# A change to a kernel

A Trainium2 kernel in Tile. Each change is traced through the code before it is run; then its result is given, and at the end why.

## The inputs

From the reference program:

~~~python
D_MODEL = 1024
BATCH = 1
SEQ = 2048
DEPTH = 1
GRID_W = 64
CTX_LEN = 256
N_DIR = 2
CONV_W = 4
EPS = 1e-6
D_MIX = D_MODEL
D_FF = 4 * D_MODEL
GDN_HD = 64
GDN_WIDTH = 3 * D_MODEL // 8
GDN_HEADS = GDN_WIDTH // GDN_HD
GDN_CHUNK = 64
LRU_WIDTH = D_MODEL // 4
LRU_BLOCKS = 4
LRU_BW = LRU_WIDTH // LRU_BLOCKS
LRU_C = 8.0
RWKV_WIDTH = D_MIX - GDN_WIDTH - LRU_WIDTH
RWKV_HD = 64
RWKV_HEADS = RWKV_WIDTH // RWKV_HD
RWKV_DECAY_RANK = 64
RWKV_A_RANK = 64
RWKV_G_RANK = 128
RWKV_GN_EPS = 6.4e-4
RWKV_SIZES = (RWKV_WIDTH, RWKV_WIDTH, RWKV_WIDTH, N_DIR * RWKV_DECAY_RANK, N_DIR * RWKV_A_RANK, RWKV_G_RANK)
RWKV_IN = sum(RWKV_SIZES)
IN_SIZES = (3 * GDN_WIDTH, GDN_WIDTH, N_DIR * GDN_HEADS, N_DIR * GDN_HEADS, LRU_WIDTH, LRU_WIDTH, RWKV_IN)
D_IN = sum(IN_SIZES)
kernel_name = "hybrid_gdn_rglru_rwkv7_prefix_dit"
F32 = jnp.float32
_first_inputs = setup_inputs
_narrow_inputs = setup_inputs
~~~

The reference program's inputs, by name, type and shape:

~~~text
x: float32 [1, 2048, 1024]
c: float32 [1, 1024]
ctx: float32 [1, 256, 1024]
c_ctx: float32 [1024]
ada_w: float32 [1, 1024, 6144]
ada_b: float32 [1, 6144]
norm_mix_pre: float32 [1, 1024]
norm_mix_post: float32 [1, 1024]
norm_ffn_pre: float32 [1, 1024]
norm_ffn_post: float32 [1, 1024]
w_in: float32 [1, 1024, 3608]
gdn_conv: float32 [1, 4, 1152]
gdn_a_log: float32 [1, 2, 6]
gdn_dt_bias: float32 [1, 2, 6]
gdn_norm: float32 [1, 64]
lru_conv: float32 [1, 4, 256]
lru_conv_b: float32 [1, 256]
lru_wa: float32 [1, 2, 4, 64, 64]
lru_ba: float32 [1, 2, 256]
lru_wx: float32 [1, 2, 4, 64, 64]
lru_bx: float32 [1, 2, 256]
lru_lambda: float32 [1, 2, 256]
rwkv_mu: float32 [1, 1536]
rwkv_w0: float32 [1, 2, 384]
rwkv_w_up: float32 [1, 2, 64, 384]
rwkv_a0: float32 [1, 2, 384]
rwkv_a_up: float32 [1, 2, 64, 384]
rwkv_g_up: float32 [1, 128, 384]
rwkv_k_k: float32 [1, 384]
rwkv_k_a: float32 [1, 384]
rwkv_r_k: float32 [1, 6, 64]
rwkv_gn_w: float32 [1, 384]
rwkv_gn_b: float32 [1, 384]
w_out: float32 [1, 1024, 1024]
ffn_up: float32 [1, 1024, 4096]
ffn_down: float32 [1, 4096, 1024]
~~~

## The kernel

This version passes the check below. Parts that the changes do not touch are left out, as marked.

~~~python
from contextlib import ExitStack
from itertools import chain, zip_longest
import concourse.bass as bass
import concourse.tile as tile
from concourse import mybir
F32 = mybir.dt.float32
F32R = mybir.dt.float32r
AF = mybir.ActivationFunctionType
ALU = mybir.AluOpType
PSUM = bass.MemoryType.PSUM
DRAM = bass.MemoryType.DRAM
ADD, SUB, MUL = ALU.add, ALU.subtract, ALU.mult
D = 1024
KD = 8
SEQ = 2048
CTX = 256
T = SEQ + CTX
NP = 9
PW = 260
# ... lines 20 to 27 left out
NCH = T // 64
# ... lines 29 to 58 left out
class K:
    def __init__(self, tc, d, es):
        self.tc, self.nc, self.d = tc, tc.nc, d
        nc = self.nc
        self.V, self.A, self.G, self.PE, self.S = nc.vector, nc.scalar, nc.gpsimd, nc.tensor, nc.sync
        self.const = es.enter_context(tc.tile_pool(name="const", bufs=1))
        self.cols = {}
        self.tables = self.section = None
        self.inside = []
        c = self.const
        self.ident = c.tile([128, 128], F32, name="ident")
        self.G.memset(self.ident, 0.0)
        self.G.affine_select(self.ident, self.ident, pattern=[[-1, 128]], compare_op=ALU.not_equal,
                             fill=1.0, base=0, channel_multiplier=1)
        self.ones2 = c.tile([128, 128], F32, name="ones2")
        self.G.memset(self.ones2, 0.0)
        self.G.memset(self.ones2[0:64, 0:64], 1.0)
        self.G.memset(self.ones2[64:128, 64:128], 1.0)
        self.ones = c.tile([128, 128], F32, name="ones")
        self.G.memset(self.ones, 1.0)
        self.flip = c.tile([128, 128], F32, name="flip")
        self.G.memset(self.flip, 0.0)
        for h in (slice(0, 64), slice(64, 128)):
            self.G.affine_select(self.flip[h, h], self.flip[h, h], pattern=[[1, 64]], compare_op=ALU.not_equal,
                                 fill=1.0, base=-63, channel_multiplier=1)
        self.params()
# ... lines 85 to 90 left out
    def act(self, out, in_, f, scale=1.0, bias=None, acc=None):
        kw = {}
        if bias is not None:
            kw["bias"] = self.col(bias)[0:out.shape[0]] if isinstance(bias, float) else bias
        if acc is not None:
            kw["accum_out"] = acc
        r = self.A.activation(out=out, in_=in_, func=f, scale=scale, **kw)
        if f in TABLED and self.section is not None:
            self.after(r.ins, self.section)
            self.inside.append(r.ins)
        return r
# ... lines 102 to 104 left out
    def table(self, name):
        if name == self.tables:
            return
        r = self.A.preload_act_table_set(name).ins
        for i in self.inside:
            self.after(r, i)
        self.tables, self.section, self.inside = name, r, []
    def tt(self, e, out, a, b, op):
        return e.tensor_tensor(out=out, in0=a, in1=b, op=op)
# ... lines 114 to 117 left out
    def stt(self, out, a, s, b, op0, op1):
        return self.V.scalar_tensor_tensor(out=out, in0=a, scalar=s, in1=b, op0=op0, op1=op1)
    def mm(self, out, l, r, start=True, stop=True):
        self.last = self.PE.matmul(out, l, r, start=start, stop=stop).ins
    def params(self):
        d, S, tc = self.d, self.S, self.tc
# ... lines 124 to 127 left out
        self.pc = {}
        with tc.tile_pool(name="par", bufs=1) as p, tc.tile_pool(name="parp", bufs=2, space=PSUM) as pp:
            for nm, rows in (("A", rowsA), ("B", rowsB)):
                n = sum(r for _, r in rows) + (1 if nm == "B" else 0)
                raw = p.tile([128, 128], F32, name=f"raw{nm}")
# ... lines 133 to 135 left out
                for k, r in rows:
                    src = d[k]
# ... lines 138 to 151 left out
def ada_load(k, wp, j, hf):
    w = wp.tile([128, KD, 512], F32, name="adawt")
    c0 = j * D + hf * 512
    k.S.dma_start(out=w, in_=k.d["ada_w"][0, :, c0:c0 + 512].rearrange("(k p) f -> p k f", p=128))
# ... lines 156 to 158 left out
    for kk in range(1, KD):
# ... lines 160 to 163 left out
def ada_first(k):
# ... lines 165 to 167 left out
    for j, nm in enumerate(("c", "c_ctx")):
        k.act(th[:, j], k.pc[nm], AF.Tanh, scale=0.5)
        k.ts(k.V, th[:, j], th[:, j], 0.5, MUL, 0.5, ADD)
        k.tt(k.V, k.cs[:, j], th[:, j], k.pc[nm], MUL)
    k.sc = c.tile([128, 2, KD], F32, name="sc")
    k.sh = c.tile([128, 2, KD], F32, name="sh")
    with tc.tile_pool(name="adaw", bufs=3) as wp, tc.tile_pool(name="adaa", bufs=2) as p, \
            tc.tile_pool(name="adap", bufs=2, space=PSUM) as pp:
        for j, o in ((1, k.sc), (0, k.sh)):
            a = [p.tile([128, D], F32, name=f"adaacc{i}") for i in range(2)]
            for hf in range(2):
                w = ada_load(k, wp, j, hf)
                f = slice(512 * hf, 512 * hf + 512)
                ada_sum(k, a[0][:, f], w, k.cs[:, 0])
                for kk in range(KD):
                    t = a[1][:, f] if kk == 0 else p.tile([128, 512], F32, name="adat", bufs=3)
                    k.act(t, w[:, kk, :], AF.Copy, scale=k.cs[:, 1, kk:kk + 1])
                    if kk > 0:
                        k.tt(k.G, a[1][:, f], a[1][:, f], t, ADD)
            for i in range(2):
                ps = pp.tile([128, KD], F32, name="adaps")
                ada_col(k, ps, a[i])
                k.tt(k.V, o[:, i], ps, k.pc["ada_b"][:, 8 * j:8 * j + 8], ADD)
    for i in range(2):
        k.stt(k.sc[:, i], k.sc[:, i], 1.0, k.pc["norm_mix_pre"], ADD, MUL)
def ada_rest(k, p, wp, pp):
    d, V = k.d, k.V
    mc = p.tile([128, 2, KD], F32, name="mc")
    for i, (j, gain, dst) in enumerate(((4, None, None), (3, None, None), (2, "norm_mix_post", "gp2"),
# ... lines 197 to 201 left out
        if i < 2:
            ps = pp.tile([128, 512], F32, name="adarps", tag="sm")
            ada_col(k, ps, acc)
            k.tt(V, mc[:, i], ps[:, 0:KD], k.pc["ada_b"][:, 8 * j:8 * j + 8], ADD)
            if i == 0:
                k.stt(mc[:, 0], mc[:, 0], 1.0, k.pc["norm_ffn_pre"], ADD, MUL)
            else:
                k.S.dma_start(out=d["modc"], in_=mc)
        else:
            br = p.tile([128, D], F32, name="br")
            gr = p.tile([128, D], F32, name="gr")
            k.S.dma_start(out=br, in_=d["ada_b"][0:1, j * D:(j + 1) * D].to_broadcast([128, D]))
            k.S.dma_start(out=gr, in_=d[gain][0:1, :].to_broadcast([128, D]))
            for hf in range(2):
                s = slice(512 * hf, 512 * hf + 512)
                ps = pp.tile([128, 512], F32, name="adarps", tag="sm")
                k.mm(ps, k.ones, acc[:, s])
                k.tt(V, br[:, s], ps, br[:, s], ADD)
                k.tt(V, br[:, s], br[:, s], gr[:, s], MUL)
            k.S.dma_start(out=d[dst], in_=br)
class NormT:
    def __init__(self, k, es, tag, bufs=2):
        self.k = k
        tc = k.tc
        self.x = es.enter_context(tc.tile_pool(name=tag + "x", bufs=bufs + 1))
        self.w = es.enter_context(tc.tile_pool(name=tag + "w", bufs=bufs))
        self.ps = es.enter_context(tc.tile_pool(name=tag + "p", bufs=4, space=PSUM))
    def rstd(self, out, ss, n, eps):
        k = self.k
        k.table("natural_log_exp_and_others")
        k.act(out, ss, AF.Ln, scale=1.0 / n, bias=eps)
        k.act(out, out, AF.Exp, scale=-0.5)
    def piece(self, xt, sc, sh):
        k = self.k
        xs = []
        for i in range(2):
# ... lines 238 to 244 left out
            xs.append(x)
        h = self.w.tile([128, KD, 256], F32, name="nh")
        for q in range(4):
            ps = self.ps.tile([128, 2, 256], F32, name="nps")
            for a in range(2):
                for i in range(2):
                    kk = 2 * q + a
                    k.PE.transpose(ps[:, a, 128 * i:128 * i + 128], xs[i][:, 128 * kk:128 * kk + 128], k.ident)
            for a in range(2):
                kk = 2 * q + a
                if a == 0:
                    k.act(h[:, kk, :], ps[:, a, :], AF.Identity, scale=sc[:, kk:kk + 1], bias=sh[:, kk:kk + 1])
                else:
                    k.ts(k.V, h[:, kk, :], ps[:, a, :], sc[:, kk:kk + 1], MUL, sh[:, kk:kk + 1], ADD)
        return h
    def split(self, h):
        k = self.k
        hi = self.w.tile([128, KD, 256], F32R, name="nhi")
        lo = self.w.tile([128, KD, 256], F32R, name="nlo")
        k.V.tensor_copy(hi, h)
        k.tt(k.G, lo, h, hi, SUB)
        return hi, lo
def make_h(k, es):
    d, tc = k.d, k.tc
    if True:
        nt = NormT(k, es, "mh")
        z = es.enter_context(tc.tile_pool(name="mhz", bufs=1))
        zf = z.tile([128, KD, 4], F32, name="zf")
        k.G.memset(zf, 0.0)
        k.S.dma_start(out=d["ht"][:, :, 0:2], in_=zf[:, :, 0:2])
        k.S.dma_start(out=d["ht"][:, :, 258:261], in_=zf[:, :, 0:3])
        k.S.dma_start(out=d["ht"][:, :, 2309:2312], in_=zf[:, :, 0:3])
        for p in (1, 2, 0, 7, 8, 3, 6, 4, 5):
            xt = []
            for i in range(2):
                t = nt.x.tile([128, D], F32, name="mhx")
                src = d["ctx"][0, 128 * i:128 * i + 128, :] if p == 0 else \
                    d["x"][0, 256 * (p - 1) + 128 * i:256 * (p - 1) + 128 * i + 128, :]
                k.S.dma_start(out=t, in_=src)
                xt.append(t)
            j = 1 if p == 0 else 0
            h = nt.piece(xt, k.sc[:, j], k.sh[:, j])
# ... lines 287 to 293 stand in the diff
        self.hp = es.enter_context(tc.tile_pool(name=tag + "h", bufs=hb))
        self.pp = es.enter_context(tc.tile_pool(name=tag + "p", bufs=psb, space=PSUM))
        self.nw = 0
    def weight(self, i, c0, m):
        k = self.k
        raw = self.raw.tile([128, KD, 128], F32, name="wraw", tag="raw")
        k.S.dma_start(out=raw[:, :, 0:m], in_=k.d["w_in"][0, :, c0:c0 + m].rearrange("(k p) f -> p k f", p=128))
        hi = self.w.tile([128, KD, m], F32R, name=f"whi{i}")
        lo = self.w.tile([128, KD, m], F32R, name=f"wlo{i}")
        k.A.copy(hi, raw[:, :, 0:m])
        k.tt(k.V if i % 2 == 0 else k.G, lo, raw[:, :, 0:m], hi, SUB)
# ... lines 305 to 309 left out
    def passes(self, sets):
        self.weights(sets[0])
        ahead = self.load(0)
        for s, cols in enumerate(sets):
            more = sets[s + 1] if s + 1 < len(sets) else ()
            for i in range(len(sets[s - 1]) if s else len(cols), len(cols)):
                self.weight(i, *cols[i])
            for p in range(NP):
                h = ahead
                if p + 1 < NP or more:
                    ahead = self.load((p + 1) % NP)
                self.coming = more if p + 1 == NP else ()
                yield s, p, h
    def load(self, p):
        k = self.k
        out = []
# ... lines 326 to 337 stand in the diff
        ps = self.pp.tile([128, 512], F32, name="proj")
# ... lines 339 to 347 stand in the diff
        if f < len(self.coming):
            self.weight(f, *self.coming[f])
        return ps
    def feat(self, f, h, a=0, b=PW):
        return drain(self.parts(f, h, a, b))
def drain(parts):
    while True:
        try:
            next(parts)
        except StopIteration as e:
            return e.value
def rsq(k, out, ps, scale, eps):
    k.act(out, ps, AF.Ln, scale=scale, bias=eps)
    k.act(out, out, AF.Exp, scale=-0.5)
def to_rows(k, pool, work, dst, src, tags=("rows0", "rows1")):
    n = [work.tile([128, 4, 192], F32, name=f"rows{i}", tag=tags[i], bufs=1) for i in range(2)]
    for c2 in range(2):
        ps = pool.tile([128, 2, 192], F32, name="nps", tag="sm")
        for cc in range(2):
            c = 2 * c2 + cc
            for pr in range(3):
                for par in range(2):
                    h, o = HALF[par], HALF[1 - par]
                    k.mm(ps[o, cc, 64 * pr:64 * pr + 64], src(h, pr, c), k.ident[h, h])
        (k.A.copy if c2 == 0 else k.V.tensor_copy)(n[0][:, 2 * c2:2 * c2 + 2, :], ps)
    for c2 in range(2):
        ps = pool.tile([128, 2, 192], F32, name="nps", tag="sm")
        k.mm(ps, k.flip, n[0][:, 2 * c2:2 * c2 + 2, :])
        (k.V.tensor_copy if c2 == 0 else k.A.copy)(n[1][:, 2 * c2:2 * c2 + 2, :], ps)
    for i in range(2):
        for to in dst(i):
            k.S.dma_start(out=to, in_=n[i])
def gdn_features(k, es):
# ... lines 381 to 392 stand in the diff
        for a, b in ((0, 2), (2, 3)):
            ps = sm.tile([128, 2, 256], F32, name="gssq", tag="sm")
            for j in range(a, b):
                k.mm(ps[:, j - a, :], k.ones2, sq[:, j, :])
            k.act(sq[:, a:b, :], ps[:, 0:b - a, :], AF.Ln, scale=scale, bias=scale * 1e-6)
        k.act(sq, sq, AF.Exp, scale=-0.5)
        k.tt(V, y, y, sq, MUL)
        yr = w.tile([128, 3, 256], F32, name="gyr", bufs=1)
        V.tensor_copy(c4(yr), c4(y)[:, :, :, ::-1])
        for dd, v in enumerate((y, yr)):
            for j in range(3):
                k.S.dma_start(out=d["kq"][dd, :, 4 * p:4 * p + 4, s, j, :],
# ... lines 405 to 409 left out
    before = None
    tiles = lambda c: [(c + 128 * j, 128) for j in range(3)]
    for s, p, h in pj.passes([tiles(GW) + [(C_BA, 24)], tiles(0), tiles(2 * GW)]):
        y = w.tile([128, 3, 256], F32, name="gy")
        f0 = (3, 0, 6)[s]
        for j in range(3):
            ps = yield from pj.parts(j, h)
            k.act(y[:, j, :], ps[:, 0:256], AF.Copy, scale=cw[:, f0 + j:f0 + j + 1])
            for tap in range(1, 4):
                k.stt(y[:, j, :], ps[:, tap:tap + 256], cw[:, 9 * tap + f0 + j:9 * tap + f0 + j + 1], y[:, j, :], MUL, ADD)
            yield
        if s == 0:
            ps = yield from pj.parts(3, h, 2, 258)
# ... lines 423 to 425 left out
        if before:
            yield from normed(*before)
            before = None
        if s == 1 and p > 0:
            next(gt, None)
        k.table("silu_and_others")
        k.act(y, y, AF.Silu)
        if s < 2:
            sq = w.tile([128, 3, 256], F32, name="gsq", bufs=1)
# ... lines 435 to 439 left out
def lru_features(k, es):
    d, tc, V, A, G = k.d, k.tc, k.V, k.A, k.G
    rec = Lru(k, es)
    with ExitStack() as e2:
        pj = Proj(k, e2, "z")
# ... lines 445 to 447 left out
        for s, p, h in pj.passes(sets):
            for i, (c, _) in enumerate(sets[s]):
# ... lines 450 to 452 left out
                ps = yield from pj.parts(i, h, 2, 258)
                if c < C_LX:
                    z = w.tile([128, 256], F32, name="z")
                    k.table("silu_and_others")
# ... lines 457 to 460 left out
                else:
                    k.table("exp_and_others")
                    rec.gate(p, j, ps)
                yield
    with ExitStack() as e2:
        aw = e2.enter_context(tc.tile_pool(name="adarw", bufs=2))
        ap = e2.enter_context(tc.tile_pool(name="adar", bufs=1))
        pp = e2.enter_context(tc.tile_pool(name="lp", bufs=2, space=PSUM))
        yield from ada_rest(k, ap, aw, pp)
    with ExitStack() as e2:
        yield from rec.run(e2)
    yield from rec.finish()
    with ExitStack() as e2:
        yield from rwkv_out(k, e2)
def rwkv_out(k, es):
    d, tc, V, A, G, pc = k.d, k.tc, k.V, k.A, k.G, k.pc
    w = es.enter_context(tc.tile_pool(name="ro", bufs=2))
    pp = es.enter_context(tc.tile_pool(name="rop", bufs=2, space=PSUM))
    k.table("natural_log_exp_and_others")
    for p in range(NP - 1):
        t = slice(256 * p, 256 * p + 256)
        o, o2, bv, rg = [w.tile([128, 3, 256], F32, name=n) for n in ("ro0", "ro1", "robv", "rorg")]
        for x, src in ((o, d["yo"][0]), (o2, d["yo"][1]), (bv, d["bv"]), (rg, d["rg"])):
            k.S.dma_start(out=x, in_=src[:, :, t])
        k.tt(G, o, o, o2, ADD)
        for a, b in ((0, 2), (2, 3)):
            ps = pp.tile([128, 2, 256], F32, name="rops")
            for j in range(a, b):
                k.mm(ps[:, j - a, :], k.ones2, o[:, j, :])
            k.stt(o[:, a:b, :], ps[:, 0:b - a, :], -1.0 / 64, o[:, a:b, :], MUL, ADD)
        yield
        k.act(o2, o, AF.Square)
        for a, b in ((0, 2), (2, 3)):
            ps = pp.tile([128, 2, 256], F32, name="rops")
            for j in range(a, b):
                k.mm(ps[:, j - a, :], k.ones2, o2[:, j, :])
            rsq(k, o2[:, a:b, :], ps[:, 0:b - a, :], 1.0 / 64, 6.4e-4)
        k.tt(V, o2, o2, o, MUL)
        for j in range(3):
            k.ts(V, o2[:, j, :], o2[:, j, :], pc["rwkv_gn_w"][:, j:j + 1], MUL, pc["rwkv_gn_b"][:, j:j + 1], ADD)
        k.tt(G, o2, o2, bv, ADD)
        k.tt(G, o2, o2, rg, MUL)
        k.S.dma_start(out=d["ro"][:, :, t], in_=o2)
        yield
def gates(k, es):
    d, tc, V, A, G = k.d, k.tc, k.V, k.A, k.G
    p = es.enter_context(tc.tile_pool(name="gt", bufs=1))
    def col(name, dd):
        t = p.tile([54, 1], F32, name=f"{name}{dd}")
        k.S.dma_start(out=t, in_=d[name][0, dd, :].rearrange("(h o) -> h o", o=1).unsqueeze(1).to_broadcast([6, 9, 1]))
# ... lines 511 to 516 left out
        k.S.dma_start(out=d["gb"][a, dd].rearrange("h (n t) -> (h n) t", t=256), in_=x)
    msk = p.tile([54, 16, 16], F32, name="msk")
    G.memset(msk, 1.0)
    for dd in range(2):
        b = p.tile([54, 256], F32, name="b", tag=("gsps", "c")[dd])
        k.S.dma_start(out=b, in_=d["ba"][6 * dd:6 * dd + 6, :].rearrange("h (n t) -> (h n) t", t=256))
# ... lines 523 to 526 left out
    for dd in range(2):
# ... lines 528 to 531 left out
        k.S.dma_start(out=x, in_=d["ba"][12 + 6 * dd:18 + 6 * dd, :].rearrange("h (n t) -> (h n) t", t=256))
# ... lines 533 to 553 left out
        pre = p.tile([54, 4, 4], F32, name="pre")
# ... lines 555 to 569 left out
def rwkv_sweep(k, pj):
    d, tc, V, A, G = k.d, k.tc, k.V, k.A, k.G
    pc = k.pc
    with ExitStack() as es:
        c1 = es.enter_context(tc.tile_pool(name="rc", bufs=1))
# ... lines 575 to 596 left out
        for nm in ("rwkv_w_up", "rwkv_a_up", "rwkv_g_up"):
            up = c1.tile([128, RW], F32, name=nm)
            src = d[nm][0]
# ... lines 600 to 610 left out
        ahead = pj.load(order[0])
        for i, p in enumerate(order):
            h = ahead
            if i + 1 < NP:
                ahead = pj.load(order[i + 1])
# ... lines 616 to 636 left out
            kk = w.tile([128, 3, 256], F32, name="kk")
# ... lines 638 to 655 left out
            for dd in range(2):
                pk = w.tile([128, 4, 3, 4, 64], F32, name="pk")
                c = w.tile([128, 3, 256], F32, name="c")
                e3 = w.tile([128, 3, 256], F32, name="e3")
                lw = w.tile([128, 3, 256], F32, name="lw")
# ... lines 661 to 705 left out
def front(k):
    ada_first(k)
    with ExitStack() as es:
        pj = Proj(k, es, "r", psb=3)
# ... lines 710 to 714 left out
    V = k.V
# ... lines 716 to 719 left out
    k.act(e, e, AF.Exp, scale=-1.0)
# ... lines 721 to 731 left out
class Lru:
    def __init__(self, k, es):
        self.k, tc = k, k.tc
        self.w = es.enter_context(tc.tile_pool(name="lw", bufs=1))
        self.x = []
        for j in range(2):
            lx = self.w.tile([128, HPAD], F32, name=f"lx{j}")
            for s in (slice(0, 2), slice(258, 261), slice(2309, 2312)):
                k.G.memset(lx[:, s], 0.0)
            self.x.append(lx)
    def put(self, p, j, ps):
        if p == 0:
            self.k.A.copy(self.x[j][:, 2:258], ps[:, 0:256])
        else:
            self.k.A.copy(self.x[j][:, 261:261 + SEQ].rearrange("p (w r) -> p r w", r=ROWS)[:, 4 * p - 4:4 * p, :],
                          ps[:, 0:256].rearrange("p (r w) -> p r w", w=GRID_W))
    def gate(self, p, j, ps):
# ... lines 749 to 753 left out
        k.act(u, u, AF.Tanh, scale=0.7978845608028654)
        k.stt(u, u, 1.0, ps[:, 0:256], ADD, MUL)
        k.S.dma_start(out=k.d["gg"][:, j, 256 * p - 256:256 * p], in_=u)
    def run(self, es):
        k, w = self.k, self.w
        d, tc, V, A, G, pc = k.d, k.tc, k.V, k.A, k.G, k.pc
        toks = [(0, CTX)] + [(CTX + 512 * i, 512) for i in range(4)]
        c1 = es.enter_context(tc.tile_pool(name="lc", bufs=1))
        pp = es.enter_context(tc.tile_pool(name="lp", bufs=2, space=PSUM))
        wg = c1.tile([128, 2, 2, 2, 128], F32, name="wg")
        G.memset(wg, 0.0)
        for a, nm in ((0, "lru_wa"), (1, "lru_wx")):
            for dd in range(2):
                for b in range(2):
                    s = slice(64 * b, 64 * b + 64)
                    k.S.dma_start(out=wg[s, a, dd, :, s], in_=d[nm][0, dd, b::2].rearrange("n k j -> k n j"))
        sp = c1.tile([128, 4], F32, name="sp")
        k.ts(V, sp, pc["lru_lambda"], -1.0, MUL)
        k.table("exp_and_others")
        softplus(k, c1, sp, 128, 4, "lsp")
        s8 = c1.tile([128, 4], F32, name="s8")
        k.ts(V, s8, sp, 8.0, MUL)
        n8 = c1.tile([128, 4], F32, name="n8")
        k.ts(V, n8, sp, -8.0, MUL)
        cw, cb = pc["lru_conv"], pc["lru_conv_b"]
        xc = None
        def conv(j):
            lx = self.x[j]
            for o, n in toks:
# ... lines 783 to 785 left out
                for tap in range(1, 4):
                    k.stt(y, lx[:, s + tap:s + tap + n], cw[:, 2 * tap + j:2 * tap + j + 1], y, MUL, ADD)
                yield
        def first(j, dd, r, iv, th):
            i4 = 2 * dd + j
            for o, n in toks:
                s = slice(o, o + n)
                k.table("sigmoid_and_others")
                for a, out, b in ((0, r, "lru_ba"), (1, iv, "lru_bx")):
                    ps = pp.tile([128, 512], F32, name="lps")
                    k.mm(ps[:, 0:n], wg[:, a, dd, j, :], xc[:, s])
                    k.act(out[:, s], ps[:, 0:n], AF.Sigmoid, bias=pc[b][:, i4:i4 + 1])
                k.tt(G, iv[:, s], iv[:, s], xc[:, s], MUL)
                yield
            for o, n in toks:
                s = slice(o, o + n)
                k.table("exp_and_others")
                k.act(th[:, s], r[:, s], AF.Tanh, scale=s8[:, i4:i4 + 1])
                k.act(r[:, s], r[:, s], AF.Exp, scale=n8[:, i4:i4 + 1])
                a2 = c1.tile([128, 512], F32, name="la2", bufs=2)[:, 0:n]
                k.tt(G, a2, r[:, s], r[:, s], MUL)
                k.stt(th[:, s], a2, 1.0, th[:, s], ADD, MUL)
                yield
        def second(j, dd, r, iv, th):
            hs = self.x[j][:, 0:SEQ]
            last = 0.0
            for o, n in toks if dd == 0 else toks[:1] + toks[:0:-1]:
                s = slice(o, o + n)
                k.table("sqrt_and_others")
# ... lines 815 to 817 left out
                hh = hs[:, o - CTX:o - CTX + n] if dd == 0 and o > 0 else th[:, s]
                V.tensor_tensor_scan(out=f(hh), data0=f(r[:, s]), data1=f(iv[:, s]), initial=last, op0=MUL, op1=ADD)
                if o > 0 and dd == 1:
                    l = slice(o - CTX, o - CTX + n)
                    k.tt(G, hs[:, l], hs[:, l], hh, ADD)
                t = c1.tile([128, 1], F32, name="lst", bufs=3)
                V.tensor_copy(t, hh[:, 0:1] if dd else hh[:, n - 1:n])
                last = t
                yield
        for j in range(2):
            xc = c1.tile([128, T], F32, name="xc")
            yield from conv(j)
            for dd in range(2):
                t = [c1.tile([128, T], F32, name=nm) for nm in ("lr", "li", "lth")]
                yield from first(j, dd, *t)
                yield from second(j, dd, *t)
    def finish(self):
        k, d = self.k, self.k.d
        for j in range(2):
            hs = self.x[j][:, 0:SEQ]
            for i in range(4):
                l = slice(512 * i, 512 * i + 512)
                gg = self.w.tile([128, 512], F32, name="lgg", bufs=2)
                k.S.dma_start(out=gg, in_=d["gg"][:, j, l])
                gv = gg.rearrange("p (r w) -> p r w", w=GRID_W)
                k.stt(gv, hs.rearrange("p (w r) -> p r w", r=ROWS)[:, 8 * i:8 * i + 8, :], 0.5, gv, MUL, MUL)
                k.S.dma_start(out=d["lo"][:, j, l], in_=gg)
                yield
def piece_of(dd, b):
    return b if dd == 0 or b == 0 else NP - b
def slot_of(dd, i):
    return i if dd == 0 else 3 - i
class Lanes:
    def __init__(self, k, es):
        self.k = k
        self.p = es.enter_context(k.tc.tile_pool(name="ln", bufs=1))
    def invert(self, mu, y, n, psp, upper=False):
        k = self.k
        V, G, A = k.V, k.G, k.A
        q = [slice(32 * i, 32 * i + 32) for i in range(4)]
        fst, snd = (q[0], q[2]), (q[1], q[3])
        c0, c1 = slice(0, 32), slice(32, 64)
        sw = lambda t: t.rearrange("p r c -> p c r")
        ml = self.p.tile([128, 32, 32], F32, name="ml")
# ... lines 862 to 867 stand in the diff
            G.affine_select(yl, ml, pattern=[[-1, 32], [1, 32]], compare_op=ALU.is_ge, fill=0.0, base=-1,
                            channel_multiplier=0)
        V.memset(yl.rearrange("p r c -> p (r c)")[:, 0:1024:33], 1.0)
        tmp = self.p.tile([128, 256], F32, name="ltmp")
        for j in range(1, 31):
            m = 31 - j
            t = tmp[:, 0:j * m].rearrange("p (a i) -> p a i", i=m)
            k.tt(V, t, yl[:, 0:j, j:j + 1].to_broadcast([128, j, m]), ml[:, j:j + 1, j + 1:32].to_broadcast([128, j, m]), MUL)
            s = yl[:, 0:j, j + 1:32]
            k.tt(V, s, s, t, ADD)
            if j % 3 == 0:
                yield
        x = self.p.tile([128, 32, 32], F32, name="x", tag="ml")
        V.transpose(out=x.rearrange("p u i -> p i u"), in_=yl)
        for part, cc in ((slice(0, 128), c1), (fst[0], c0), (fst[1], c0)):
            V.transpose(out=y[part, :, cc].rearrange("p u i -> p i u"), in_=sw(yl[part]))
        for u0 in range(0, n, 16):
            m = min(16, n - u0)
# ... lines 886 to 892 stand in the diff
                A.copy(c[s, 0:m, :], pc[s, 0:m, :])
            py = psp.tile([128, 16, 32], F32, name="lmy", tag="gg")
            for u in range(m):
                for f, s in zip(fst, snd):
                    k.mm(py[f, u, :], c[s, u, :], y[s, u0 + u, c1])
            for f in fst:
# ... lines 899 to 936 stand in the diff
    c1 = es.enter_context(tc.tile_pool(name="gc1", bufs=1))
    colt = c1.tile([128, NCH, 18], F32, name="colt")
    neg = c1.tile([128, 64], F32, name="neg")
    G.memset(neg, 0.0)
    for h in half:
        G.affine_select(neg[h], neg[h], pattern=[[1, 64]], compare_op=ALU.is_ge, fill=-1e30, base=0, channel_multiplier=-1)
    mu = c1.tile([128, 32, 64], F32, name="mu")
    ys = [c1.tile([128, 32, 64], F32, name=f"y{i}") for i in range(2)]
    with tc.tile_pool(name="grow", bufs=1) as rp, tc.tile_pool(name="growp", bufs=2, space=PSUM) as psr:
        rows = rp.tile([64, NCH, 2, 64], F32, name="rows")
        G.memset(rows, 0.0)
        for a in range(3):
            for dd in range(2):
                for par in range(2):
                    o = 32 * (1 - par) + 6 * a + 3 * dd
                    for q in range(2):
                        k.S.dma_start(out=rows[o:o + 3, :, q, :], in_=d["gb"][a, dd, par::2, :].rearrange("h (c t) -> h c t", t=64))
        for c0 in range(0, NCH, 8):
            m = min(8, NCH - c0)
            ps = psr.tile([128, 8, 64], F32, name="gps")
            for c in range(m):
# ... lines 958 to 1037 stand in the diff
        u0 = 12 * dd + 3 * sl
        s, s2 = st[dd], ch.tile([128, 2, 3, 64], F32, name=f"s{dd}")
        st[dd] = s2
        z = psc.tile([128, 3, 64], F32, name="gps")
        for r in range(3):
            for par in range(2):
                h, o = half[par], half[1 - par]
# ... lines 1045 to 1051 stand in the diff
            k.tt(G, se[h], s[h, par], el[h].to_broadcast([64, 3, 64]), MUL)
        yield
        v = psc.tile([128, 3, 64], F32, name="gps")
        for r in range(3):
            for o in half:
                k.mm(v[o, r, :], ys[b % 2][o, u0 + r, :], r_[o, r, :])
        bt = colt[:, c, 12 + 3 * dd:15 + 3 * dd].unsqueeze(2).to_broadcast([128, 3, 64])
        for par in range(2):
            o = half[1 - par]
            k.tt(V, s[o, par], v[o], bt[o], MUL)
        yield
        ds = psc.tile([128, 3, 64], F32, name="gps")
        for r in range(3):
            for par in range(2):
                h, o = half[par], half[1 - par]
                k.mm(ds[h, r, :], kn[o, r, :], s[o, par, r, :])
        for par in range(2):
            h = half[par]
            k.tt(V, s2[h, par], se[h], ds[h], ADD)
        yield
        if p > 0:
            out = psc.tile([128, 3, 64], F32, name="gps")
            for r in range(3):
                for par in range(2):
                    k.mm(out[half[par], r, :], s[:, par, r, :], qa[:, par, r, :])
            os = ch.tile([128, 3, 64], F32, name=f"o{dd}")
            A.copy(os[:, :, ::-1] if dd else os, out)
            t = 64 * (c - 4)
            k.S.dma_start(out=d["go"][dd, :, :, t:t + 64], in_=os)
        yield
    return chains(head, gram, load, lambda b: ln.invert(mu, ys[b % 2], 24, psg), step)
def rwkv_mixer(k, es, ln):
# ... lines 1084 to 1090 stand in the diff
    msk = c1.tile([128, 2, 64], F32, name="msk")
    G.memset(msk, 1.0)
    for eq in range(2):
        for h in half:
            G.affine_select(msk[h, eq, :], msk[h, eq, :], pattern=[[1, 64]], compare_op=ALU.is_ge,
                            fill=0.0, base=eq - 1, channel_multiplier=-1)
    mu = c1.tile([128, 32, 64], F32, name="mu")
    ys = [c1.tile([128, 32, 64], F32, name=f"y{i}") for i in range(2)]
    for t in (mu, *ys):
        G.memset(t, 0.0)
    wend = c1.tile([128, 2, 3, NCH], F32, name="wend")
    k.S.dma_start(out=wend, in_=d["we"].rearrange("d p r c -> p d r c"))
    pre, late = {}, {}
    def head(b):
        pass
    def gram(dd, b, i):
        sl = slot_of(dd, i)
        c = 4 * piece_of(dd, b) + sl
# ... lines 1109 to 1115 stand in the diff
            A.copy(zl[h, par], pk[h, :, 0, :])
            ge = psg.tile([128, 3, 128], F32, name="rg", tag="gg")
            for r in range(3):
                k.mm(ge[:, r, :], pk[h, r, 1:3, :].rearrange("p a t -> p (a t)"), pk[h, r, 0:4:3, :])
            A.copy(mu[h, u:u + 3, :], ge[h, :, 0:64])
            k.tt(V, am[:, par], ge[:, :, 64:128], msk[:, 1:2, :].to_broadcast([128, 3, 64]), MUL)
            k.tt(V, zl[o, par], ge[o, :, 0:64], msk[o, 0:1, :].to_broadcast([64, 3, 64]), MUL)
        pre[dd, b, i] = (am, zl)
    def values(dd, b, i):
        return d["vr"][dd, :, 4 * piece_of(dd, b) + slot_of(dd, i)].rearrange("p a (r x) -> p a r x", x=64)
    st = []
    for dd in range(2):
        s = ch.tile([128, 2, 3, 64], F32, name=f"s{dd}")
        k.S.dma_start(out=s, in_=values(dd, 0, 0))
        for par in range(2):
            G.memset(s[half[par], par], 0.0)
        st.append(s)
    def load(dd, b, i):
        c = 4 * piece_of(dd, b) + slot_of(dd, i)
        uv = ld.tile([128, 2, 3, 64], F32, name="uv", bufs=4)
        k.S.dma_start(out=uv, in_=values(dd, b, i))
        rt = ld.tile([128, 3, 64], F32, name="rt", bufs=4)
        k.S.dma_start(out=rt, in_=d["pk"][dd, :, c, :, 3, :])
        kw = ld.tile([128, 3, 2, 64], F32, name="kw", bufs=2)
        k.S.dma_start(out=kw, in_=d["pk"][dd, :, c, :, 1:3, :])
        kbn = ld.tile([128, 3, 128], F32, name="kbn", bufs=4)
        k.tt(G, kw, kw, wend[:, dd, :, c:c + 1].unsqueeze(3).to_broadcast([128, 3, 2, 64]), MUL)
        tp = psc.tile([128, 3, 128], F32, name="rps")
        for r in range(3):
            k.PE.transpose(tp[:, r, :], kw[:, r].rearrange("p a t -> p (a t)"), k.ident)
        A.copy(kbn, tp)
        late[dd, b, i] = (*pre.pop((dd, b, i)), kbn, uv, rt)
    def step(dd, b, i):
        am, zl, kbn, uv, rt = late.pop((dd, b, i))
        p = piece_of(dd, b)
        sl = slot_of(dd, i)
        c = 4 * p + sl
        u0 = 12 * dd + 3 * sl
        s, s2 = st[dd], ch.tile([128, 2, 3, 64], F32, name=f"s{dd}")
        st[dd] = s2
        if (b, i) < (NP - 1, 3):
            k.S.dma_start(out=s2, in_=values(dd, *divmod(4 * b + i + 1, 4)))
        z = psc.tile([128, 3, 64], F32, name="rps")
        for r in range(3):
            for par in range(2):
                k.mm(z[half[par], r, :], zl[:, par, r, :], s[:, par, r, :])
# ... lines 1162 to 1164 left out
        for par in range(2):
            h = half[par]
            k.tt(G, se[h], s[h, par], wend[h, dd, :, c:c + 1].to_broadcast([64, 3, 64]), MUL)
        yield
        u = psc.tile([128, 3, 64], F32, name="rps")
        for r in range(3):
            for h in half:
                k.mm(u[h, r, :], ys[b % 2][h, u0 + r, :], zz[h, r, :])
        V.tensor_copy(uv[half[0], 0], u[half[0]])
        A.copy(uv[half[1], 1], u[half[1]])
        yield
        ds = psc.tile([128, 3, 64], F32, name="rps")
        for r in range(3):
            for par in range(2):
                h = half[par]
                k.mm(ds[h, r, :], kbn[:, r, h], uv[:, par, r, :])
        for par in range(2):
            h = half[par]
            k.tt(V, s2[h, par], se[h], ds[h], ADD)
        yield
        if p > 0:
            out = psc.tile([128, 3, 64], F32, name="rps")
            for r in range(3):
                for par in range(2):
                    h = half[par]
                    k.mm(out[h, r, :], s[h, par, r, :], rt[h, r, :], True, False)
                    k.mm(out[h, r, :], uv[:, par, r, :], am[:, par, r, :], False, True)
            os = ch.tile([128, 3, 64], F32, name=f"o{dd}")
            A.copy(os[:, :, ::-1] if dd else os, out)
# ... lines 1194 to 1196 left out
    return chains(head, gram, load, lambda b: ln.invert(mu, ys[b % 2], 24, psg, True), step)
def weave(k, main, side, rate, lead):
    owe = 0.0
    while True:
        with k.tc.high_priority(lead):
            if next(main, True):
                break
        owe += rate
        while owe >= 1.0:
            owe -= 1.0
            next(side, None)
    for _ in side:
# ... lines 1209 to 1213 left out
def split_w(k, pool, raw, name, i, shape):
    hi = pool.tile(shape, F32R, name=name + "hi")
    lo = pool.tile(shape, F32R, name=name + "lo")
    k.A.copy(hi, raw)
    k.tt(k.V if i % 2 == 0 else k.G, lo, raw, hi, SUB)
    return hi, lo
PIECES = [3, 4, 2, 5, 1, 6, 0, 7]
def out_proj(k):
    d, tc, V, A, G = k.d, k.tc, k.V, k.A, k.G
    with ExitStack() as es:
        w = es.enter_context(tc.tile_pool(name="ow", bufs=1))
        m = es.enter_context(tc.tile_pool(name="om", bufs=2))
        ps_p = es.enter_context(tc.tile_pool(name="op", bufs=4, space=PSUM))
        nt = NormT(k, es, "on", 1)
        mc = w.tile([128, 2, KD], F32, name="omc")
        k.S.dma_start(out=mc, in_=d["modc"])
        gp = w.tile([128, D], F32, name="ogp")
        k.S.dma_start(out=gp, in_=d["gp2"])
        wo = []
        for kk in range(KD):
            raw = m.tile([128, D], F32, name="oraw")
# ... lines 1235 to 1291 left out
def ffn(k):
    d, tc, V, A, G = k.d, k.tc, k.V, k.A, k.G
    NF = DFF // 128
    with ExitStack() as es:
        c1 = es.enter_context(tc.tile_pool(name="fc", bufs=1))
        gp = c1.tile([128, D], F32, name="fgp")
        k.S.dma_start(out=gp, in_=d["gp5"])
        for hf in range(2):
            pieces = PIECES[4 * hf:4 * hf + 4]
            with ExitStack() as e2:
                acc_p = e2.enter_context(tc.tile_pool(name=f"fa{hf}", bufs=1))
                acc = acc_p.tile([128, 8, D], F32, name="facc")
                with ExitStack() as e3:
                    hp = e3.enter_context(tc.tile_pool(name=f"fh{hf}", bufs=1))
                    uw = e3.enter_context(tc.tile_pool(name=f"fu{hf}", bufs=3))
# ... lines 1307 to 1310 left out
                    hh, hl = [], []
# ... lines 1312 to 1320 left out
                    for f2 in range(NF // 2):
                        acts, downs = [], []
                        for fi in range(2):
                            f = 2 * f2 + fi
                            raw = uw.tile([128, KD, 128], F32, name="uraw", bufs=2)
# ... lines 1326 to 1360 left out
                with tc.tile_pool(name=f"fo{hf}", bufs=3) as fo:
# ... lines 1362 to 1401 left out
~~~

## The check

Each version is built for the chip and then run in the instruction-level simulator with its race detector on. The run must end, and the outputs must be finite and agree with the reference within bounds. A version can fail by a data race, a semaphore race, a deadlock, NaN or inf, wrong values, a read of memory that it has not written, or a refusal by the build. The simulator fills memory that was never written with NaN and refuses most reads of bytes that still belong to an earlier tile. Tile gives a tile its slot at its first write; tiles of one tag take their slots in the order in which the code first writes them, while other ready work may be reordered; a deadlock over slots is found when the kernel is built. The race detector takes semaphore waits and drains, with what follows from them, as order. Queue order serves between TensorE's matmuls and transposes, except in the row-tile case below; on another engine it does not order a compute instruction's write after an earlier compute instruction's read, whatever the distance. It also counts as data races, when nothing orders them, two engines on one PSUM bank and 32-partition quadrant, reads included; two matmuls from different row tiles of one tiling mode into one bank and quadrant; and two Pool instructions in which different Q7 cores both read or both write the same 16 partitions, the cores being counted from each operand's start partition. A wait on an engine's compute instruction covers its earlier compute instructions. Most reads of SBUF or PSUM bytes last written under another tensor's name are refused, padding included.

## Change 1, to the kernel above

~~~diff
--- before.py
+++ after.py
@@ -287,7 +287,7 @@
             o = poff(p) + 2
             k.S.dma_start(out=d["ht"][:, :, o:o + 256], in_=h)
 class Proj:
-    def __init__(self, k, es, tag, psb=2, rawb=2, hb=4):
+    def __init__(self, k, es, tag, psb=2, rawb=2, hb=8):
         self.k, tc = k, k.tc
         self.w = es.enter_context(tc.tile_pool(name=tag + "w", bufs=1))
         self.raw = es.enter_context(tc.tile_pool(name=tag + "r", bufs=rawb))
@@ -326,12 +326,13 @@
         o = poff(p)
         for q in range(2):
             raw = self.raw.tile([128, 4, PW], F32, name="hraw", tag="raw")
-            hh = self.hp.tile([128, 4, PW], F32R, name="hh")
-            hl = self.hp.tile([128, 4, PW], F32R, name="hl")
             k.S.dma_start(out=raw, in_=k.d["ht"][:, 4 * q:4 * q + 4, o:o + PW])
-            k.A.copy(hh, raw)
-            k.tt(k.G, hl, raw, hh, SUB)
-            out.append((hh, hl))
+            for x in (raw[:, 0:2, :], raw[:, 2:4, :]):
+                hh = self.hp.tile([128, 2, PW], F32R, name="hh")
+                hl = self.hp.tile([128, 2, PW], F32R, name="hl")
+                k.A.copy(hh, x)
+                k.tt(k.G, hl, x, hh, SUB)
+                out.append((hh, hl))
         return out
     def parts(self, f, h, a=0, b=PW):
         k = self.k
@@ -339,9 +340,9 @@
         m = self.hi[f].shape[2]
         n = 0
         for kk in range(KD):
-            hh, hl = h[kk // 4]
+            hh, hl = h[kk // 2]
             for w, x in ((self.hi[f], hh), (self.hi[f], hl), (self.lo[f], hh)):
-                k.mm(ps[0:m, 0:b - a], w[:, kk, :], x[:, kk % 4, a:b], n == 0, n == 3 * KD - 1)
+                k.mm(ps[0:m, 0:b - a], w[:, kk, :], x[:, kk % 2, a:b], n == 0, n == 3 * KD - 1)
                 n += 1
             if kk % 3 == 2:
                 yield
@@ -381,12 +382,13 @@
     d, tc, V, A, G = k.d, k.tc, k.V, k.A, k.G
     cw = k.pc["gdn_conv"]
     c4 = lambda v: v.rearrange("p r (n t) -> p r n t", t=64)
-    pj = Proj(k, es, "g")
+    pj = Proj(k, es, "g", hb=6)
     w = es.enter_context(tc.tile_pool(name="gfw", bufs=2))
     sm = es.enter_context(tc.tile_pool(name="gss", bufs=2, space=PSUM))
     gt = gates(k, es)
     def rows(p, y, dst):
-        to_rows(k, sm, w, lambda i: [d[dst][i, :, 4 * p:4 * p + 4, :]], lambda h, pr, c: y[h, pr, 64 * c:64 * c + 64])
+        to_rows(k, sm, w, lambda i: [d[dst][i, :, 4 * p:4 * p + 4, :]], lambda h, pr, c: y[h, pr, 64 * c:64 * c + 64],
+                ("gsq", "gyr"))
     def normed(p, y, sq, s):
         scale = 64.0 if s else 1.0
         k.table("natural_log_exp_and_others")
@@ -862,6 +864,9 @@
         yl = self.p.tile([128, 32, 32], F32, name="yl")
         for part, cc in ((slice(0, 128), c0), (snd[0], c1), (snd[1], c1)):
             V.transpose(out=sw(ml[part]), in_=mu[part, :, cc].rearrange("p u i -> p i u"))
+        mo = self.p.tile([128, 24, 32], F32, name="mo")
+        for f in fst:
+            A.copy(mo[f, 0:n, :], mu[f, 0:n, c1])
         if not upper:
             A.copy(yl, ml)
         else:
@@ -886,7 +891,7 @@
             pc = psp.tile([128, 16, 32], F32, name="lmc", tag="gg")
             for u in range(m):
                 for f, s in zip(fst, snd):
-                    k.mm(pc[s, u, :], mu[f, u0 + u, c1], x[f, u0 + u, :])
+                    k.mm(pc[s, u, :], mo[f, u0 + u, :], x[f, u0 + u, :])
             yield
             c = self.p.tile([128, 16, 32], F32, name="lc")
             for s in snd:
@@ -899,38 +904,37 @@
                 A.copy(y[f, u0:u0 + m, c1], py[f, 0:m, :])
             yield
 def chains(head, gram, load, lanes, step):
-    def ready(b):
-        for i in range(4):
-            for dd in range(2):
-                gram(dd, b, i)
-                yield
-        yield from lanes(b)
-    head(0)
-    yield from ready(0)
+    def grams(b):
+        if b < NP:
+            head(b)
+            for i in range(4):
+                for dd in range(2):
+                    gram(dd, b, i)
+                    yield
+    def inverses(b):
+        if b < NP:
+            yield from lanes(b)
+    yield from grams(0)
+    yield from inverses(0)
+    yield from grams(1)
     for dd in range(2):
         load(dd, 0, 0)
     for b in range(NP):
-        more = b + 1 < NP
-        if more:
-            head(b + 1)
-        ahead = ready(b + 1) if more else iter(())
+        inv, ahead = inverses(b + 1), grams(b + 2)
         for i in range(4):
             both = [step(dd, b, i) for dd in range(2)]
             for n, _ in enumerate(both[0]):
                 next(both[1])
                 yield
-                if n == 1:
+                if n == 1 and (b, i) < (NP - 1, 3):
                     for dd in range(2):
-                        if i < 3:
-                            load(dd, b, i + 1)
-                for _ in range(1 if i < 2 else 2):
-                    if next(ahead, True) is None:
-                        yield
-        for _ in ahead:
+                        load(dd, *divmod(4 * b + i + 1, 4))
+                if next(inv, True) is None:
+                    yield
+                if n % 2 == 1 and next(ahead, True) is None:
+                    yield
+        for _ in inv:
             yield
-        if more:
-            for dd in range(2):
-                load(dd, b + 1, 0)
 def gdn_mixer(k, es, ln):
     d, tc, V, A, G = k.d, k.tc, k.V, k.A, k.G
     half = HALF
@@ -958,80 +962,88 @@
                 k.PE.transpose(ps[:, c, :], rows[:, c0 + c].rearrange("p a t -> p (a t)"), k.ident[0:64, 0:64])
             for par in range(2):
                 V.tensor_copy(colt[half[par], c0:c0 + m, :], ps[half[par], 0:m, 32 * par:32 * par + 18])
-    ld = es.enter_context(tc.tile_pool(name="gld", bufs=13))
+    ld = es.enter_context(tc.tile_pool(name="gld", bufs=2))
     w = es.enter_context(tc.tile_pool(name="gmw", bufs=2))
     ch = es.enter_context(tc.tile_pool(name="gch", bufs=2))
-    psg = es.enter_context(tc.tile_pool(name="gpg", bufs=1, space=PSUM))
+    psg = es.enter_context(tc.tile_pool(name="gpg", bufs=2, space=PSUM))
     psc = es.enter_context(tc.tile_pool(name="gpc", bufs=2, space=PSUM))
-    kzs = [c1.tile([128, 3, 2, 64], F32, name=f"kz{i}") for i in range(3)]
+    kzs = [c1.tile([128, 3, 2, 64], F32, name=f"kz{i}") for i in range(4)]
     for t in (mu, *ys, *kzs):
         G.memset(t, 0.0)
     v4 = lambda x: x.rearrange("p r (c i) -> p r c i", i=64)
-    hd, pre, late = {}, {}, {}
+    hd, ee, late = {}, {}, {}
+    def spread(dd, b, i0, n, dst, o):
+        c = 4 * piece_of(dd, b) + i0
+        for par in range(2):
+            src = d["gb"][0, dd, par::2, 64 * c:64 * c + 64 * n].unsqueeze(0).to_broadcast([64, 3, 64 * n])
+            k.S.dma_start(out=dst[half[1 - par if o else par]], in_=src)
+    def decays():
+        if k.tables not in ("exp_and_others", "natural_log_exp_and_others"):
+            k.table("exp_and_others")
     def head(b):
         for dd in range(2):
-            p = piece_of(dd, b)
-            c0 = 4 * p
-            e = w.tile([128, 3, 256], F32, name="e", bufs=4)
-            dm = w.tile([128, 3, 256], F32, name="dm")
-            t = slice(256 * p, 256 * p + 256)
-            for par in range(2):
-                src = d["gb"][0, dd, par::2, t].unsqueeze(0).to_broadcast([64, 3, 256])
-                k.S.dma_start(out=e[half[par]], in_=src)
-                k.S.dma_start(out=dm[half[1 - par]], in_=src)
+            c0 = 4 * piece_of(dd, b)
+            dm = w.tile([128, 3, 256], F32, name="dm", bufs=4)
+            spread(dd, b, 0, 4, dm, True)
             col = colt[:, c0:c0 + 4, 3 * dd:3 * dd + 3].rearrange("p c r -> p r c").unsqueeze(3).to_broadcast([128, 3, 4, 64])
             k.tt(G, v4(dm), v4(dm), col, SUB)
             k.tt(G, v4(dm), v4(dm), neg.unsqueeze(1).unsqueeze(1).to_broadcast([128, 3, 4, 64]), ADD)
-            if k.tables not in ("exp_and_others", "natural_log_exp_and_others"):
-                k.table("exp_and_others")
-            k.act(e, e, AF.Exp)
+            decays()
             k.act(dm, dm, AF.Exp)
-            hd[dd, b] = (e, dm)
+            hd[dd, b] = dm
     def gram(dd, b, i):
-        dm = hd[dd, b][1]
         sl = slot_of(dd, i)
         c = 4 * piece_of(dd, b) + sl
-        cc = slice(64 * sl, 64 * sl + 64)
-        kz = kzs[(8 * b + 2 * i + dd) % 3]
-        kq = ld.tile([128, 2, 3, 64], F32, name="kq", bufs=2)
-        qa = ld.tile([128, 2, 3, 64], F32, name="qa")
-        d2 = ld.tile([128, 3, 64], F32, name="d2", bufs=2)
+        kz = kzs[(8 * b + 2 * i + dd) % 2]
+        kq = ld.tile([128, 3, 64], F32, name="kq")
+        d2 = ld.tile([128, 3, 64], F32, name="d2")
         for par in range(2):
             k.S.dma_start(out=kz[half[par], :, 1 - par, :], in_=d["kq"][dd, half[par], c, 0])
-        k.S.dma_start(out=kq, in_=d["kq"][dd, :, c])
-        k.tt(G, d2, dm[:, :, cc], colt[:, c, 12 + 3 * dd:15 + 3 * dd].unsqueeze(2).to_broadcast([128, 3, 64]), MUL)
-        ps = psg.tile([128, 3, 128], F32, name="gg")
+        k.S.dma_start(out=kq, in_=d["kq"][dd, :, c, 0])
+        k.tt(G, d2, hd[dd, b][:, :, 64 * sl:64 * sl + 64], colt[:, c, 12 + 3 * dd:15 + 3 * dd].unsqueeze(2).to_broadcast([128, 3, 64]), MUL)
+        ps = psg.tile([128, 3, 64], F32, name="gg")
         for r in range(3):
-            k.mm(ps[:, r, :], kz[:, r], kq[:, :, r, :])
+            k.mm(ps[:, r, :], kz[:, r], kq[:, r, :])
         u = 12 * dd + 3 * sl
-        for par in range(2):
-            o = half[1 - par]
-            k.tt(V, qa[o, par], ps[o, :, 64:128], dm[o, :, cc], MUL)
-        k.stt(mu[:, u:u + 3, :], ps[:, :, 0:64], -1.0, d2, MUL, MUL)
-        pre[dd, b, i] = qa
+        k.stt(mu[:, u:u + 3, :], ps, -1.0, d2, MUL, MUL)
     def load(dd, b, i):
         sl = slot_of(dd, i)
         c = 4 * piece_of(dd, b) + sl
-        qa = pre.pop((dd, b, i))
-        e = hd[dd, b][0][:, :, 64 * sl:64 * sl + 64]
+        if i == 0:
+            e = w.tile([128, 3, 256], F32, name="e", bufs=4)
+            spread(dd, b, 0, 4, e, False)
+            decays()
+            k.act(e, e, AF.Exp)
+            ee[dd] = e
+        e = ee[dd][:, :, 64 * sl:64 * sl + 64]
+        kz = kzs[2 + (8 * b + 2 * i + dd) % 2]
         kq = ld.tile([128, 2, 3, 64], F32, name="kqe", bufs=4)
+        qa = ld.tile([128, 2, 3, 64], F32, name="qa", bufs=4)
         vn = ld.tile([128, 3, 64], F32, name="vn", bufs=4)
         kn = ld.tile([128, 3, 64], F32, name="kn", bufs=4)
         k.S.dma_start(out=kq, in_=d["kq"][dd, :, c])
         k.S.dma_start(out=kn, in_=d["kg"][dd, :, c, :].rearrange("p (r x) -> p r x", x=64))
         k.S.dma_start(out=vn, in_=d["vg"][dd, :, c, :].rearrange("p (r x) -> p r x", x=64))
+        ps = psg.tile([128, 3, 64], F32, name="gg")
+        for par in range(2):
+            A.copy(kz[half[par], :, 1 - par, :], kq[half[par], 0])
+        for r in range(3):
+            k.mm(ps[:, r, :], kz[:, r], kq[:, 1, r, :])
+        for par in range(2):
+            h, o = half[par], half[1 - par]
+            k.tt(V, qa[o, par], ps[o], hd[dd, b][o, :, 64 * sl:64 * sl + 64], MUL)
+            k.tt(G, qa[h, par], kq[h, 1], e[h], MUL)
         k.tt(G, kq[:, 0], kq[:, 0], e, MUL)
-        for par in range(2):
-            k.tt(G, qa[half[par], par], kq[half[par], 1], e[half[par]], MUL)
-        k.tt(G, kn, kn, colt[:, c, 6 + 3 * dd:9 + 3 * dd].unsqueeze(2).to_broadcast([128, 3, 64]), MUL)
-        late[dd, b, i] = (kq, qa, vn, kn)
+        for r in range(3):
+            k.act(kn[:, r, :], kn[:, r, :], AF.Copy, scale=colt[:, c, 6 + 3 * dd + r:7 + 3 * dd + r])
+        late[dd, b, i] = (kq, qa, vn, kn, e[:, :, 63:64])
     st = []
     for dd in range(2):
         s = ch.tile([128, 2, 3, 64], F32, name=f"s{dd}")
         G.memset(s, 0.0)
         st.append(s)
     def step(dd, b, i):
-        kq, qa, vn, kn = late.pop((dd, b, i))
+        kq, qa, vn, kn, el = late.pop((dd, b, i))
         p = piece_of(dd, b)
         sl = slot_of(dd, i)
         c = 4 * p + sl
@@ -1045,7 +1057,6 @@
                 k.mm(z[o, r, :], kq[h, 0, r, :], s[h, par, r, :])
         r_ = ch.tile([128, 3, 64], F32, name=f"r{dd}", bufs=1)
         k.tt(V, r_, vn, z, SUB)
-        el = v4(hd[dd, b][0])[:, :, sl, 63:64]
         se = ch.tile([128, 3, 64], F32, name=f"se{dd}", bufs=1)
         for par in range(2):
             h = half[par]
@@ -1084,7 +1095,7 @@
     d, tc, V, A, G = k.d, k.tc, k.V, k.A, k.G
     half = HALF
     c1 = es.enter_context(tc.tile_pool(name="rc1", bufs=1))
-    ld = es.enter_context(tc.tile_pool(name="rld", bufs=12))
+    ld = es.enter_context(tc.tile_pool(name="rld", bufs=16))
     ch = es.enter_context(tc.tile_pool(name="rch", bufs=2))
     psg = es.enter_context(tc.tile_pool(name="rpg", bufs=2, space=PSUM))
     psc = es.enter_context(tc.tile_pool(name="rpc", bufs=2, space=PSUM))
@@ -1109,7 +1120,7 @@
         u = 12 * dd + 3 * sl
         am = ld.tile([128, 2, 3, 64], F32, name="am")
         zl = ld.tile([128, 2, 3, 64], F32, name="zl")
-        pk = ld.tile([128, 3, 4, 64], F32, name="pk", bufs=3)
+        pk = ld.tile([128, 3, 4, 64], F32, name="pk", bufs=2)
         k.S.dma_start(out=pk, in_=d["pk"][dd, :, c])
         for par in range(2):
             h, o = half[par], half[1 - par]
~~~

### Trace

1. Hunks, in order.
 - `Proj`: `hb` goes from 4 to 8.
 - `load`: each `raw` is split into two pairs of `hh`/`hl` [128,2,260], 2080 B each.
 - `parts`: indices become `kk // 2` and `kk % 2`.
 - `gdn_features`: `hb=6`; `to_rows` takes the tags `gsq` and `gyr`.
 - `invert`: new tile `mo` [128,24,32] holds `mu[fst, :, c1]`, and the matmul reads it.
 - `chains`: grams run two blocks ahead and inverses one; loads follow the step index.
 - `gdn_mixer`: `gld` bufs 13 to 2, `gpg` 1 to 2, four `kz`, `dm` bufs 4; `e`, `qa` and a matmul move to `load`; `el` travels in `late`.
 - `rwkv_mixer`: `rld` bufs 12 to 16, `pk` 3 to 2.

2. Projection indices. For q=0 the list receives channels 0-1 and 2-3; for q=1 it receives 4-5 and 6-7. With kk=0, `h[0]`, `x[:,0]`; kk=5, `h[2]`, `x[:,1]`; kk=7, `h[3]`, `x[:,1]`. All channels match, and the group still has 24 matmuls with start at n=0 and stop at n=23.

3. Does `hb=6` starve `passes`? The current piece holds 4 and the next takes 2, then its third waits for `h[0]` of the current piece, last read in the last feature. That raw (q=1) keeps one of two `raw` slots. A `weight` raw needs the other, freed once the first two pairs are written. The features themselves need neither the waiting pair nor the new weights, so their matmuls can be placed and free `h[0]`. No cycle.

4. Tags `gsq` and `gyr`: 4·192·4 = 3072 B and 3·256·4 = 3072 B. `sq` is read by `k.tt(V, y, y, sq, MUL)` in `normed`, which runs before the next `sq` is created. `n[0]` and `n[1]` are each written whole, in two halves of `c2`, before being read out. The call sites of `rows` are in left-out lines; nothing printed conflicts.

5. `mo`: written for `fst` partitions 0-31 and 64-95, units 0 to n=24. It is read at `mo[f, u0 + u, :]` with u0+u at most 23, the same partitions. `A.copy` within SBUF is legal. Every read of `mu` visible in `invert` now stands before its first yield.

6. `chains` counts. A gdn `step` yields 4 times, so n is 0..3 and `ahead` advances at n=1 and 3: 2·4 = 8 calls for 8 grams. The first `next(inv)` at n=0 reads `mu` for b+1 before the first gram of b+2 writes it at n=1. Data order is sound: block b+2 is complete in `mu` when loop b ends, and `ys[(b+1) % 2]` differs from the `ys[b % 2]` in use. At the end, b=8 makes both generators empty.

7. rwkv slots. Sixteen `am` tiles cover blocks b and b+1. The 17th, written by the gram at i=0, n=1, waits for the `am` of `step(0,b,0)`, read at n=3 when p > 0. The blocked gram may hold a `psg` bank, but rwkv's `step` and `load` use `psc` only, so the step reaches its read and releases it. This closes.

8. Space. In the rwkv pool, `am` and `zl` add 2·4·1536 = 12288 B and `pk` drops 3072. `mo` adds 3072. If `gdn_features` is resident beside it, its `hb=6` saves 8320 and the tag sharing 6144. In gdn, `gld` falls from 36864 to 21504 B, while `dm`, `kz` and `mo` add 6144+1536+3072. PSUM for gdn is 2+2 banks, no more than rwkv's own 2+2. The pairing of phases is in left-out lines; no total can be formed, but growth is small or negative.

9. `dm` slots in gdn. `dm = w.tile(..., name="dm", bufs=4)` serves both directions under one tag. `grams(0)` and `grams(1)` write dm(0,0), dm(1,0), dm(0,1), dm(1,1): four slots, all taken. In loop b=0, i=0, n=1, `ahead` calls `head(2)`, which needs a fifth and a sixth. When is the first released? `load` now reads `hd[dd, b]` in `k.tt(V, qa[o, par], ps[o], hd[dd, b][...])`. For block 0 its last read is `load(dd,0,3)`, called at i=2, n=1. dm(.,1) is needed later still. So dm(0,2) waits for a `load(dd,0,3)` read that the code places later.

10. Can `load(dd,0,3)` get ahead of the waiting work, as the rwkv step could? It needs `ps = psg.tile(..., name="gg")`, bufs=2, a tag shared with `gram` and with `lmc`/`lmy`. In code order after the loads for i=1:
 - i=0, n=1: gram(0,2,0) writes a `gg` tile. Its matmul needs only `kz` and `kq`. The tile is freed by `k.stt(mu[...], ps, -1.0, d2, MUL, MUL)`.
 - i=0, n=3: gram(1,2,0) writes another `gg` tile, freed by its own `stt`.
 - i=1, n=1: `load(0,0,2)` wants a third.

11. Do those two `stt`s run? `d2` comes from `k.tt(G, d2, hd[dd, b][...], colt...)`, with `hd[0,2]` and `hd[1,2]` being the tiles without a slot. So both `gg` banks stay occupied. First writes under a tag keep code order, so `load(0,0,2)` cannot take a bank before those grams. Inverse tiles in the same tag only add to the queue.

12. The cycle is: dm(0,2) waits for release of dm(0,0) or dm(1,0); that waits for `load(dd,0,3)`; that waits for a `gg` bank behind gram(0,2,0) and gram(1,2,0); those wait for dm(0,2) and dm(1,2). Reordering of other ready work does not help, because both tags are ordered. Nor does the gdn `step` free either one.

13. Remaining gdn places. `kz` indices 0-1 serve grams and 2-3 loads, with the zero halves never overwritten: `kz[half[par], :, 1 - par, :]` in both. `kn` scaling uses a [128,1] scale on ScalarE, legal. `e` is written whole by two half-partition DMAs before `Exp`. `el` is a slice of `e`, last read in the step for i=3; four `e` slots cover two blocks.

14. The only fault found is the slot cycle over `dm` and `gg`. It needs no particular timing and lies in the first loop trip of gdn's `chains`. Forecast: the build finds a deadlock while scheduling the gdn mixer.

Verdict before the run: it deadlocks (chance of passing: 4 in 100).

### Result

The version deadlocked.

~~~text
DeadlockException: Deadlock detected!
Tile dm_18842 (needed by I-18843, InstDMACopy from kernel.py::979) is waiting for a slot of tag 'dm' (without tag= or offset=, a tile's tag is its name) of pool 'gmw' (bufs=4); all of that tag's slots are held by dm_17818, dm_17825, dm_18427, dm_18433.
Tile e_20940 (needed by I-20941, InstDMACopy from kernel.py::979) is waiting for a slot of tag 'e' (without tag= or offset=, a tile's tag is its name) of pool 'gmw' (bufs=4); all of that tag's slots are held by e_18621, e_18646, e_19659, e_19684.
Tile lgg_25772 (needed by I-25773, InstDMACopy from kernel.py::843) is waiting for a slot of tag 'lgg' (without tag= or offset=, a tile's tag is its name) of pool 'lw' (bufs=2); all of that tag's slots are held by lgg_25680, lgg_25757.
Tile gg_19067 (needed by I-19070, InstMatmult from kernel.py::121) is waiting for a slot of tag 'gg' (without tag= or offset=, a tile's tag is its name) of pool 'gpg' (bufs=2); all of that tag's slots are held by gg_18860, gg_18943.
Tile kq_19378 (needed by I-19382, InstDMACopy from kernel.py::1002) is waiting for a slot of tag 'kq' (without tag= or offset=, a tile's tag is its name) of pool 'gld' (bufs=2); all of that tag's slots are held by kq_19117, kq_19201.
Tile kqe_19663 (needed by I-19667, InstDMACopy from kernel.py::1024) is waiting for a slot of tag 'kqe' (without tag= or offset=, a tile's tag is its name) of pool 'gld' (bufs=4); all of that tag's slots are held by kqe_19060, kqe_19081, kqe_19323, kqe_19344.
Tile vn_19931 (needed by I-19935, InstDMACopy from kernel.py::1026) is waiting for a slot of tag 'vn' (without tag= or offset=, a tile's tag is its name) of pool 'gld' (bufs=4); all of that tag's slots are held by vn_19325, vn_19346, vn_19665, vn_19690.
[cut]
~~~

## Trying a fix

Steps 9 to 12 found it: dm_18842 is the fifth tile under `dm` (`gmw`, `bufs=4`), and gg_18860 and gg_18943, filling `gpg`'s two banks, are the blocked grams' tiles. Three blocks need six `dm`; per-step `e` tiles pay for them. The message is cut.

~~~diff
--- before.py
+++ after.py
@@ -972,5 +972,5 @@
         G.memset(t, 0.0)
     v4 = lambda x: x.rearrange("p r (c i) -> p r c i", i=64)
-    hd, ee, late = {}, {}, {}
+    hd, late = {}, {}
     def spread(dd, b, i0, n, dst, o):
         c = 4 * piece_of(dd, b) + i0
@@ -984,5 +984,5 @@
         for dd in range(2):
             c0 = 4 * piece_of(dd, b)
-            dm = w.tile([128, 3, 256], F32, name="dm", bufs=4)
+            dm = w.tile([128, 3, 256], F32, name="dm", bufs=6)
             spread(dd, b, 0, 4, dm, True)
             col = colt[:, c0:c0 + 4, 3 * dd:3 * dd + 3].rearrange("p c r -> p r c").unsqueeze(3).to_broadcast([128, 3, 4, 64])
@@ -1010,11 +1010,8 @@
         sl = slot_of(dd, i)
         c = 4 * piece_of(dd, b) + sl
-        if i == 0:
-            e = w.tile([128, 3, 256], F32, name="e", bufs=4)
-            spread(dd, b, 0, 4, e, False)
-            decays()
-            k.act(e, e, AF.Exp)
-            ee[dd] = e
-        e = ee[dd][:, :, 64 * sl:64 * sl + 64]
+        e = w.tile([128, 3, 64], F32, name="e", bufs=4)
+        spread(dd, b, sl, 1, e, False)
+        decays()
+        k.act(e, e, AF.Exp)
         kz = kzs[2 + (8 * b + 2 * i + dd) % 2]
         kq = ld.tile([128, 2, 3, 64], F32, name="kqe", bufs=4)
~~~

With six `dm`, `head(b + 2)` waits only for block b-1, whose last `load` precedes it in the code, so the `gg` cycle is gone. Four small `e` tiles hold this step and the next. `dm` grows by 6144 B and `e` shrinks by 9216 B, so `gmw` gets smaller. The risks are the other pools' space, a fault that the deadlock hid in left-out lines, and more frequent table choices in `load`. Chance of passing: 72 in 100.

The patched version passed the check.

The pass confirms that the slot cycle is gone and that the patched pools fit; the patched version was not run on a chip. The patch cures the fault and keeps both leads, the grams' and the inverses'. It gives up one `e` load and `Exp` per block and direction for four smaller ones. The pass does not prove the need of that space hunk.

## Why change 1 failed

The deciding rule comes from the stated check: tiles of one tag are first written in code order, so a later reader cannot overtake a blocked gram to a bank. In the kernel before the change `qa` took `dm` inside `gram`, one block ahead, so `dm` was released without any `load`. Now the last reader of `dm` is in `load`, behind grams two blocks ahead.

On a chip. The build stops while the instructions are being ordered, so no program exists and nothing reaches a chip.

The trace in hindsight. The forecast of a deadlock was right, and steps 9 to 12 decided it. Step 8's pairing of phases and step 4's call sites of `rows` rested on left-out lines. The pass of the patched version settles, for the build and the simulator, that its space suffices, with `gmw` 3072 B smaller than in the failing version, and that the other hunks pass the check together.

To carry over. When a change makes a producer run further ahead or moves the last reader of its tiles to a later stage, count the tiles live per tag against `bufs`, and check whether that reader needs a slot of another tag queued behind the blocked producer.
